# A change to a kernel

A Trainium2 kernel in raw Bass. Each change is traced through the code before it is run; then its result is given, and at the end why.

## The inputs

From the reference program:

~~~python
D_MODEL = 1024
BATCH = 1
SEQ = 256
DEPTH = 2
CHUNK = 64
N_MIXERS = 2
EPS = 1e-6
GDN_QK_HEADS = 8
GDN_V_HEADS = 16
GDN_HEAD_DIM = 128
GDN_QK_WIDTH = GDN_QK_HEADS * GDN_HEAD_DIM
GDN_V_WIDTH = GDN_V_HEADS * GDN_HEAD_DIM
GDN_CONV_CH = 2 * GDN_QK_WIDTH + GDN_V_WIDTH
GDN_IN_WIDTH = GDN_CONV_CH + GDN_V_WIDTH + 2 * GDN_V_HEADS
CONV_WIDTH = 4
FOX_HEADS = 16
FOX_HEAD_DIM = 64
FOX_WIDTH = FOX_HEADS * FOX_HEAD_DIM
FOX_IN_WIDTH = 4 * FOX_WIDTH + FOX_HEADS
Q_BLOCK = 128
N_LAYERS_A = (DEPTH + 1) // 2
N_LAYERS_B = DEPTH // 2
DEPTH_2 = 1
N_HEADS = 16
N_KV_HEADS = 2
GROUP = N_HEADS // N_KV_HEADS
HEAD_DIM = 64
WINDOW = 128
BLOCK = 128
ATTN_SCALE = 1.0 / math.sqrt(HEAD_DIM)
NEG_INF = -1e30
POOL_WINDOWS = (2, 4, 8, 16)
N_POOL_GROUPS = len(POOL_WINDOWS)
POOL_GROUP = 128
POOL_W = N_POOL_GROUPS * POOL_GROUP
Q_W = N_HEADS * HEAD_DIM
KV_W = N_KV_HEADS * HEAD_DIM
IN_W = Q_W + 2 * KV_W + POOL_W + 2 * D_MODEL
PEER_HEADS = 8
N_KEYS = 128
D_KEY = 256
def setup_inputs(seed=0):
    out = dict(first_inputs(seed))
    for name, value in second_inputs(seed + 1).items():
        if name != "x":
            out[name + "_2"] = value
    return out
def setup_inputs(seed=0):
    import zlib
    import numpy as np
    out = dict(_drawn_inputs(seed))
    spreads = {}
    factors = {'b_qn_w': 3.872, 'b_kn_w': 3.876, 'b_in_2': 2.671, 'attn_sinks_2': 6.22}
    for name, (base, spread) in spreads.items():
        noise = np.random.default_rng([zlib.crc32(name.encode()), seed]).standard_normal(out[name].shape)
        drawn = base * np.exp(spread * noise) if base else spread * noise
        out[name] = __import__('jax').numpy.asarray(drawn.astype(out[name].dtype))
    for name, factor in factors.items():
        out[name] = (out[name] * factor).astype(out[name].dtype)
    return out
~~~

## The kernel

This version passes the check below. Parts that the changes do not touch are left out, as marked.

~~~python
from contextlib import ExitStack
import concourse.bass as bass
from concourse import mybir
F32 = mybir.dt.float32
R32 = mybir.dt.float32r
U32 = mybir.dt.uint32
ALU = mybir.AluOpType
ACT = mybir.ActivationFunctionType
AX_X = mybir.AxisListType.X
P = 128
D = 1024
KC = D // P
S = 256
TT = S // P
TW = 256
NEG = -1.0e30
GQ = 8
GV = 16
GCONV = 4096
FH = 16
FD = 64
IN_BLOCKS = 30
# ... lines 23 to 29 stand in the diff
T_BOUT = T_BIN + 16
T_CIN = T_BOUT + 4
T_PUP = T_CIN + 15
# ... lines 33 to 36 left out
def program(nc, x, c, norm_w, ada_w, ada_b, a_w_in, a_conv_w, a_A_log, a_dt_bias, a_norm_w, a_w_out,
# ... lines 38 to 41 left out
    with ctx:
        def sb(name, shape, dt=F32):
            return ctx.enter_context(nc.sbuf_tensor(name, shape, dt))
        def sem(name):
            return ctx.enter_context(nc.semaphore(name))
        AR = sb("arena", [P, 32768])
# ... lines 48 to 53 left out
        CONDR = sb("cond_rows", [P, KC, P])
        def at(off, n, tensor=AR):
            return tensor[:, off:off + n]
        RAW = [at(0, 2048, RAW01), at(2048, 2048, RAW01), at(28672, 2048), at(30720, 2048)]
        RAW = [r.rearrange("p (k n) -> p k n", k=KC) for r in RAW]
        X = at(0, 2048).rearrange("p (a n) -> p a n", a=TT)
        GATE = at(2048, 2048).rearrange("p (l n) -> p l n", l=2)
        BLK = at(4096, 8192).rearrange("p (b t) -> p b t", t=S)
# ... lines 62 to 72 left out
        ones = small(128)
# ... lines 74 to 76 left out
        COLS = small(238)
# ... lines 78 to 85 left out
        MC = small(16)
        MC2 = small(2)
# ... lines 88 to 91 left out
        heads16 = small(3)
        eA = small(1)
# ... lines 94 to 98 left out
        pshare = small(768)
        NGT = pshare[:, 0:32].rearrange("p (c h) -> p c h", c=2)
        BT = pshare[:, 32:64].rearrange("p (c h) -> p c h", c=2)
        EGT = pshare[:, 64:80]
        NBE = pshare[:, 80:96]
        NM = pshare[:, 96:100].rearrange("p (g a) -> p g a", g=2)
        SUMS = pshare[:, 100:104].rearrange("p (g a) -> p g a", g=2)
        ESK = pshare[:, 104:108].rearrange("p (g a) -> p g a", g=2)
# ... lines 107 to 113 stand in the diff
        tile_done = sem("tile_done")
        bank_free = sem("bank_free")
        ada_free = sem("ada_free")
# ... lines 117 to 120 left out
        mod_T, mod_cols, mod_diag, gate_ready = (
            sem("mod_T"), sem("mod_cols"), sem("mod_diag"), sem("gate_ready"))
        x_ready = sem("x_ready")
        nt_ss, nt_ln, nt_rstd, nt_xn, nt_T, nt_h = (
            sem("nt_ss"), sem("nt_ln"), sem("nt_rstd"), sem("nt_xn"), sem("nt_T"), sem("nt_h"))
# ... lines 126 to 134 stand in the diff
            return [sem(f"{name}0"), sem(f"{name}1")]
        h_gb, h_row, h_eg, h_dta, h_dt, h_lt, h_xt, h_xm, h_xT, h_x0, h_vs, h_vT, h_bv, h_kd = (
            sem("h_gb"), sem("h_row"), sem("h_eg"), sem("h_dta"), sem("h_dt"), sem("h_lt"), sem("h_xt"),
            sem("h_xm"), sem("h_xT"), sem("h_x0"), sem("h_vs"), sem("h_vT"), sem("h_bv"), sem("h_kd"))
# ... lines 139 to 163 left out
        block = ctx.enter_context(nc.Block())
        def raw_slot(base, u):
            return (base + u) % 4
# ... lines 167 to 173 stand in the diff
            return 2 * n * stages * i + (2 * n * stage + n * (g + 1) + more)
        def tile_no(base, i, u):
            return 4 * i + (base - N_ADA + u + 1)
        def product_no(base, i, u):
            return tile_no(base, i, u) - (8 if base >= T_BIN else 0)
        def bank(base, u):
            return ps[(base - N_ADA + u) % 2]
        def conv_col(tap, b):
            return COLS[:, tap * 32 + b:tap * 32 + b + 1]
        CW, CN, CB, CP, CMX, CFF, CAN, CQN, CKN, CC = 0, 128, 144, 174, 178, 186, 194, 195, 196, 197
        CADA = 206
        VEC_ROWS = 110
        S1 = at(T0, 128)
# ... lines 187 to 201 left out
        BG = at(T0 + 10752, 512)
        TLY = AR[0:16, T0 + 9984:T0 + 10240]
        TLE = AR[0:16, T0 + 10240:T0 + 10496]
        TLL = AR[0:16, T0 + 10496:T0 + 10752]
# ... lines 206 to 217 left out
        LMASK = at(27648, 1024)
        nm1T = LMASK[:, 0:128]
        lvl = [LMASK[:, 128 * (j + 1):128 * (j + 2)] for j in range(6)]
# ... lines 221 to 226 stand in the diff
        aK, aVS = at(aq + 1536, 256), at(aq + 1792, 256)
        aVP = at(aq + 2048, 512).rearrange("p (a g n) -> p a g n", a=2, g=2)
        aNC = two(at(aq + 2560, 512))
# ... lines 230 to 281 left out
        @block.sync
        def _(sp):
# ... lines 284 to 289 stand in the diff
                src = w[:, bass.ds(col, TW)].rearrange("(k p) n -> p k n", p=P)
                sp.dma_start(RAW[raw_slot(base, u)][:, 0:k, :], src).then_inc(raw_in[raw_slot(base, u)], 16)
            def ada(u):
                load(0, 0, u, ada_w[0], TW * u)
            sp.sem_inc(raw_free, 4)
# ... lines 295 to 298 left out
            for src, n in vec_rows:
                dst = S2[r:r + n, :]
                if len(src.shape) == 3:
                    dst = dst.rearrange("r (q i) -> r q i", q=4)
                sp.dma_start(dst, src).then_inc(vec_in, 16)
                r += n
            for w in (b_qn_w, b_kn_w):
                for half in range(2):
                    sp.dma_start(S2[r:r + 1, half * FD:half * FD + FD], w).then_inc(vec_in, 16)
                r += 1
            sp.dma_start(S2[r:r + 8, :], c.rearrange("a (k p) -> (a k) p", p=P)).then_inc(vec_in, 16)
            sp.dma_start(S2[r + 8:r + 9, :], a_norm_w).then_inc(vec_in, 16)
            r += 9
            for l in range(2):
# ... lines 313 to 327 stand in the diff
            sp.dma_start(TWA, a_w_in[0, :, 6144:6176].rearrange("(k p) n -> p k n", p=P)).then_inc(rows_in, 16)
# ... lines 329 to 345 stand in the diff
            with sp.Fori(0, 4) as i:
                for u in range(4):
                    load(T_BIN, i, u, b_w_in[0], 4 * TW * i + TW * u)
            for u in range(4):
                load(T_BOUT, 0, u, b_w_out[0], TW * u)
            sp.wait_ge(x_ready, 2)
            sp.dma_start(FNW, first_final_w.unsqueeze(0).broadcast_to([P, D])).then_inc(fn_in, 16)
            with sp.Fori(0, 3) as i:
                for u in range(4):
                    load(T_CIN, i, u, w_in[0], 4 * TW * i + TW * u)
            sp.wait_ge(x_ready, 4)
            sp.dma_start(WG, w_pool_grp[0].rearrange("j c d -> c j d")).then_inc(wg_in, 16)
            for u in range(12, 15):
                load(T_CIN, 0, u, w_in[0], TW * u)
            for u in range(4):
                load(T_PUP, 0, u, w_pool_up[0], TW * u, rows=512)
# ... lines 362 to 365 left out
            def load_quads(u):
                sp.wait_ge(lo_ready, T_WQ + u - N_ADA - 3)
                slot = raw_slot(T_WQ, u)
                for q in range(4):
                    src = w_query[0, 256 * q:256 * q + 256, TW * u:TW * u + TW].rearrange("(k i) n -> i k n", i=32)
                    sp.dma_start(RAW[slot][32 * q:32 * q + 32, :, :], src).then_inc(raw_in[slot], 16)
# ... lines 372 to 377 left out
            sp.wait_ge(lo_ready, T_END - N_ADA)
            def load_experts(u, row):
                for q in range(4):
                    src = u_experts[0, row, 256 * q:256 * q + 256].rearrange("(a j) c -> j a c", j=32)
                    sp.dma_start(URAW[u][32 * q:32 * q + 32, :].rearrange("p (a c) -> p a c", a=4), src).then_inc(u_in[u], 16)
# ... lines 383 to 399 left out
        def _(pool):
# ... lines 401 to 451 left out
            for j in range(4):
                src = BLK[:, 10 + j, :]
                for m in range(j + 1):
# ... lines 455 to 458 left out
                    src = dst
# ... lines 460 to 466 left out
        def _(act):
            def exp_and_ln():
                act.preload_act_table_set("natural_log_exp_and_others")
            def hi(base, i, u, k=KC):
                slot = w_slot(base, u)
                act.wait_ge(raw_in[raw_slot(base, u)], raw_count(base, i, u))
                act.wait_ge(tile_done, tile_no(base, i, u))
                act.activation(WHI[:, slot, 0:k, :], RAW[raw_slot(base, u)][:, 0:k, :], ACT.Copy).then_inc(hi_ready, 1)
            def product(base, i, u):
                act.wait_ge(tile_done, tile_no(base, i, u) + 2)
            def split_half(r, half, src, k=KC):
                ks = slice(half * k // 2, (half + 1) * k // 2)
                act.activation(XHI[:, ks, :], src[:, ks, :], ACT.Copy).then_inc(xhi_ready, 1)
# ... lines 480 to 483 left out
            def statistics(r, eps):
# ... lines 485 to 488 left out
                act.activation(lnss, ss, ACT.Ln, scale=1.0 / D, bias=eps).then_inc(nt_ln, 1)
                act.wait_ge(nt_ln, r + 1)
                act.activation(rstd, lnss, ACT.Exp, scale=-0.5).then_inc(nt_rstd, 1)
            def norm(r, scale, shift, eps, used, split):
# ... lines 493 to 496 left out
                for k in range(KC):
                    if k % 2 == 0:
                        act.wait_ge(nt_T, 4 * tr + k // 2 + 1)
                    src = ps[2 + k // 2][:, (k % 2) * S:(k % 2) * S + S]
                    if shift is None:
                        ins = act.activation(H[:, k, :], src, ACT.Copy, scale=scale(k))
                    else:
                        ins = act.activation(H[:, k, :], src, ACT.Identity, scale=scale(k), bias=shift(k))
# ... lines 505 to 508 left out
                        split_half(split, k // (KC // 2), H)
            act.wait_ge(cols_ready, 1)
# ... lines 511 to 530 stand in the diff
            def convolve(i, n):
                hi(T_AIN, i, n + 2)
                product(T_AIN, i, n)
                act.activation(CR[n % 2], bank(T_AIN, n)[:, :], ACT.Copy).then_inc(bank_free, 1)
                act.wait_ge(bank_free, 4 * i + (n + 3))
                for b in range(2):
                    act.activation(CY[n % 2][:, b, :], CR[n % 2][:, b, :], ACT.Copy,
                                   scale=COLS[:, bass.ds(8 * i + (2 * n + b + 96), 1)]).then_inc(cv_y, 1)
# ... lines 539 to 546 left out
            for u in range(8):
                if u < 7:
                    hi(T_AIN + 16, 0, u + 2)
# ... lines 550 to 557 stand in the diff
                act.activation(SQ[g][:, 256:512], BLK[:, bass.ds(j + 8, 1), :], ACT.Square).then_inc(g_sq, 1)
            def norms_a(i, more=True):
                for g in range(2):
                    act.wait_ge(g_norm, 4 * i + (2 * g + 2))
                    act.wait_ge(g_sum, 2 * i + (g + 1))
                    act.activation(RN[g], ps[6 + g][:, :], ACT.Ln, bias=eps6).then_inc(g_ln, 1)
                    if more:
                        squares_a(2 * i + (g + 2), g)
                for g in range(2):
                    act.wait_ge(g_ln, 2 * i + (g + 3))
                    act.activation(RN[g], RN[g], ACT.Exp, scale=-0.5).then_inc(g_rn, 1)
# ... lines 569 to 571 left out
            with act.Fori(0, GQ // 2 - 1) as i:
                norms_a(i)
            norms_a(GQ // 2 - 1, False)
            def values(j):
                for g in range(2):
                    act.activation(VS[g], BLK[:, bass.ds(2 * j + (16 + g), 1), :], ACT.Copy).then_inc(h_vs, 1)
            def heads(i, more=True):
                for g in range(2):
                    act.wait_ge(h_row, nth(i, g))
                    act.activation(QD[g], ps[3 + 2 * g][:, 128:256], ACT.Exp).then_inc(h_eg, 1)
                act.wait_ge(g_k0, i + 1)
                act.activation(K0, ps[6][:, 0:128], ACT.Copy).then_inc(g_k0s, 1)
                for g in range(2):
                    act.wait_ge(h_dta, nth(i, g))
                    for cc in range(2):
                        act.activation(two(DT[g])[:, cc, :], two(DT[g])[:, cc, :], ACT.Exp,
                                       bias=NGT[:, cc, bass.ds(2 * i + g, 1)]).then_inc(h_dt, 1)
                for g in range(2):
                    act.wait_ge(h_vT, nth(i, g))
                    for cc in range(2):
                        act.activation(two(BV[g])[:, cc, :], ps[2 + 2 * g][:, cc * 128:cc * 128 + 128], ACT.Copy,
                                       scale=BT[:, cc, bass.ds(2 * i + g, 1)]).then_inc(h_bv, 1)
                act.wait_ge(g_k0s, i + 1)
                for g in range(2):
                    act.wait_ge(h_dt, nth(i, g, 2))
                    act.activation(KD[g], K0, ACT.Copy, scale=two(DT[g])[:, 0, 127:128]).then_inc(h_kd, 1)
# ... lines 598 to 659 left out
            def attention(i, it0, layer_b, more=True):
                if layer_b and more:
                    squares(i + 1)
                for g in range(2):
# ... lines 664 to 668 left out
                    if not layer_b:
                        act.activation(ESK[:, g, :], NM[:, g, :], ACT.Exp,
                                       bias=sink[:, bass.ds(2 * i + (2 * it0 - 16 + g), 1)]).then_inc(a_sk, 1)
# ... lines 672 to 688 left out
            def project(u0, i, u, func):
                hi(T_CIN + u0, i, u + 1, k=kof(T_CIN + u0 + u + 1) if u0 + u + 1 == 15 else KC)
                product(T_CIN + u0, i, u)
                for b in range(2):
                    blk = 8 * i + (2 * (u0 + u) + b)
                    ins = act.activation(BLK[:, bass.ds(blk, 1), :], bank(T_CIN + u0, u)[:, b * S:b * S + S], func,
                                         bias=COLS[:, bass.ds(blk + CB, 1)])
# ... lines 696 to 713 left out
            for j in range(4):
                act.activation(PO[:, j, :], ps[4 + j // 2][:, (j % 2) * S:(j % 2) * S + S], ACT.Copy,
                               scale=COLS[:, CP + j:CP + j + 1]).then_inc(c_pos, 1)
# ... lines 717 to 801 left out
        def _(v):
            def lo(base, i, u, k=KC):
                slot = w_slot(base, u)
                v.wait_ge(hi_ready, tile_no(base, i, u))
                v.tensor_tensor(WLO[:, slot, 0:k, :], RAW[raw_slot(base, u)][:, 0:k, :],
                                WHI[:, slot, 0:k, :].bitcast(F32), ALU.subtract).then_inc(lo_ready, 1)
# ... lines 808 to 825 left out
            def residual(base, u, l):
                product(base, 0, u)
                cols = slice((u % 4) * TW, (u % 4) * TW + TW)
                if l is not None:
                    v.wait_ge(res_m, pieces[0])
                    r3 = two(RES)
                    v.tensor_tensor(r3, two(bank(base, u)[:, :]), bcast(GATE[:, l, cols], 2), ALU.mult).then_inc(bank_free, 1)
                    v.wait_ge(bank_free, product_no(base, 0, u) + 2)
                    v.tensor_tensor(X[:, :, cols], X[:, :, cols], r3, ALU.add).then_inc(res_m, 1)
                else:
                    v.tensor_tensor(X[:, :, cols], X[:, :, cols], two(bank(base, u)[:, :]), ALU.add).then_inc(bank_free, 1)
# ... lines 837 to 842 left out
            v.sem_inc(ada_free, 2)
# ... lines 844 to 846 left out
            v.tensor_copy(CONDR[:, :, :], condT.unsqueeze(2).broadcast_to([P, KC, P])).then_inc(cond_ready, 1)
            v.wait_ge(x_in, 16)
            v.sem_inc(x_ready, 1)
            norm(0)
            def modulation(l, shift, scale, n):
                bias = COLS[:, CADA + 16 * l:CADA + 16 * l + 16]
                v.tensor_tensor(NSH[:, l, :], shift, bias[:, 0:8], ALU.add).then_inc(mod_cols, 1)
                v.scalar_tensor_tensor(NSC[:, l, :], scale, 1.0, bias[:, 8:16], ALU.add, ALU.add).then_inc(mod_cols, 1)
                v.wait_ge(mod_cols, n + 2)
                v.tensor_tensor(NSC[:, l, :], NSC[:, l, :], COLS[:, CN + 8 * l:CN + 8 * l + 8], ALU.mult).then_inc(mod_cols, 1)
            for n in range(8):
                v.wait_ge(raw_free, 4 + n + 1)
                if n:
                    v.wait_ge(mod_diag, n)
                v.tensor_tensor(DIAG, two(ps[n % 2][:, 0:TW]), bcast(ident, 2), ALU.mult).then_inc(ada_free, 1)
                v.wait_ge(ada_free, n + 3)
                v.tensor_reduce(MC[:, 2 * n:2 * n + 2], DIAG, AX_X, ALU.add).then_inc(mod_diag, 1)
            v.wait_ge(mod_diag, 8)
            v.wait_ge(cols_ready, 1)
            modulation(0, MC[:, 0:8], MC[:, 8:16], 0)
            split_x(0, H)
# ... lines 868 to 877 stand in the diff
            v.wait_ge(mod_cols, 4)
# ... lines 879 to 894 stand in the diff
                    v.wait_ge(cv_y, 8 * i + 2 * u + 2)
                    for n, (tap, b) in enumerate(((2, 0), (2, 1), (1, 0), (1, 1), (0, 0), (0, 1))):
# ... lines 897 to 899 left out
                        v.scalar_tensor_tensor(CY[u % 2][:, b, sh:S], CR[u % 2][:, b, 0:S - sh],
                                               COLS[:, bass.ds(8 * i + (2 * u + b + 32 * tap), 1)],
                                               CY[u % 2][:, b, sh:S], ALU.mult, ALU.add).then_inc(cv_acc, 1)
# ... lines 903 to 912 stand in the diff
            v.sem_inc(g_norm, 4)
            with v.Fori(0, GQ // 2) as i:
# ... lines 915 to 919 left out
            v.wait_ge(g_norm, 4 + 2 * GQ)
            def begin(j):
                v.tensor_scalar(QT.unsqueeze(1), BLK[:, bass.ds(j, 1), :], 1.0, None, ALU.mult).then_inc(g_qk, 1)
                v.tensor_scalar(KT.unsqueeze(1), BLK[:, bass.ds(j + 8, 1), :], 1.0, None, ALU.mult).then_inc(g_qk, 1)
                for g in range(2):
                    v.tensor_scalar(GBh[g], BG, ident[:, bass.ds(2 * j + g, 1)], None, ALU.mult).then_inc(h_gb, 1)
            def heads(i, more=True):
                for g in range(2):
                    v.wait_ge(h_eg, nth(i, g))
                    v.wait_ge(h_out, nth(i, g))
                    v.tensor_tensor(two(DT[g]), two(ps[3 + 2 * g][:, 0:256]), bcast(negu, 2), ALU.add).then_inc(h_dta, 1)
# ... lines 931 to 938 left out
                v.wait_ge(g_qk, 2 * i + 2)
# ... lines 940 to 949 left out
                    v.tensor_tensor(xt, two(LT[g]), bcast(nm1T, 2), ALU.mult).then_inc(h_xm, 1)
                for g in range(2):
# ... lines 952 to 965 stand in the diff
                    for g in range(2):
                        v.wait_ge(h_p, nth(i, g, 1, j, 6))
# ... lines 968 to 973 left out
                for g in range(2):
                    v.wait_ge(h_s3, nth(i, g, 1, 2, 4))
                    v.wait_ge(h_bv, nth(i, g, 2))
                    v.scalar_tensor_tensor(R1[g], ps[3 + 2 * g][:, 0:128], NBE[:, bass.ds(2 * i + g, 1)],
                                           BV[g][:, 128:256], ALU.mult, ALU.add).then_inc(h_og, 1)
# ... lines 979 to 984 left out
                for g in range(2):
                    v.wait_ge(h_og, nth(i, g, 1, 1, 2))
                    zb = ZB[:, bass.ds(2 * i + g, 1), :]
# ... lines 988 to 997 stand in the diff
                for u in range(4):
                    lo(T_AOUT + 4 * kh, 0, u + 1)
            v.wait_ge(tile_done, 32 + 2)
            v.wait_ge(gate_ready, 2)
            for t in range(TT):
                for h in range(2):
                    v.tensor_tensor(RES, ps[2 + 2 * t + h][:, :], GATE[:, 0, h * 512:h * 512 + 512], ALU.mult).then_inc(aout_T, 1)
                    v.wait_ge(aout_T, 2 * t + h + 1)
                    v.tensor_tensor(X[:, t, h * 512:h * 512 + 512], X[:, t, h * 512:h * 512 + 512], RES, ALU.add).then_inc(res_m, 1)
                    v.wait_ge(res_m, 2 * t + h + 1)
# ... lines 1008 to 1015 stand in the diff
            v.wait_ge(tail_T, 2)
            v.tensor_scalar(fY, ps[2][0:16, 0:256], heads16[0:16, 2:3], None, ALU.add).then_inc(b_y, 1)
# ... lines 1018 to 1022 left out
            for cc in range(2):
                v.tensor_tensor_scan(NCB[0:16, cc * 128:cc * 128 + 128], ones[0:16, :], fL[:, cc * 128:cc * 128 + 128],
                                     0.0 if cc == 0 else NCB[0:16, 127:128], ALU.mult, ALU.add).then_inc(b_y, 1)
# ... lines 1026 to 1044 left out
            def attention(i, it0, layer_b, more=True):
# ... lines 1046 to 1056 left out
                for g in range(2):
# ... lines 1058 to 1060 left out
                    else:
                        v.wait_ge(a_sk, nth(i, g, more=2 * (it0 - 8)))
                        v.tensor_tensor(SUMS[:, g, :], SUMS[:, g, :], ESK[:, g, :], ALU.add).then_inc(a_sm, 1)
# ... lines 1064 to 1295 left out
        def _(pe):
            mm = pe.matmul
            x_round = [0]
            def x_halves(kk, k=KC):
                if kk % (k // 2) == 0:
                    pe.wait_ge(x_split, 2 * x_round[0] + kk // (k // 2) + 1)
            def columns_tile(base, i, u, k=KC):
                slot = w_slot(base, u)
                pe.wait_ge(lo_ready, tile_no(base, i, u))
# ... lines 1305 to 1314 left out
            def tokens_tile(base, i, u):
                slot = w_slot(base, u)
                pe.wait_ge(lo_ready, tile_no(base, i, u))
                pe.wait_ge(bank_free, product_no(base, i, u))
                o = bank(base, u)
                for t in range(TT):
                    for kk in range(KC):
                        if t == 0:
                            x_halves(kk)
                        for n, (xx, w) in enumerate(((XHI, WHI), (XLO, WHI), (XHI, WLO))):
                            ins = mm(o[:, t * TW:t * TW + TW], xx[:, kk, t * P:t * P + P], w[:, slot, kk, :],
                                     start=(kk == 0 and n == 0), stop=(kk == KC - 1 and n == 2))
                ins.then_inc(tile_done, 1)
            def norm(r):
                pe.wait_ge(nt_xn, 2 * (r if r < 2 else r - 1) + 2)
                for k in range(KC):
                    for t in range(TT):
                        ins = pe.transpose(ps[2 + k // 2][:, (k % 2) * S + t * P:(k % 2) * S + t * P + P],
                                           XN[:, t, k * P:k * P + P], ident)
                    if k % 2:
# ... lines 1335 to 1342 stand in the diff
            with pe.Fori(0, 2) as i:
                for u in range(4):
                    pe.wait_ge(raw_in[u], 16 * i + 16)
                    pe.wait_ge(ada_free, 4 * i + (u + 1))
                    for kk in range(KC):
# ... lines 1348 to 1360 stand in the diff
            for j in range(2):
                for kk in range(KC):
                    ins = mm(ps[2][0:16, j * 256:j * 256 + 256], TWA[:, kk, 16 * j:16 * j + 16], H[:, kk, :],
                             start=(kk == 0), stop=(kk == KC - 1))
            ins.then_inc(tail_T, 1)
            x_round[0] = 0
# ... lines 1367 to 1383 stand in the diff
                B_ = [ps[3], ps[5]]
                for g in range(2):
                    pe.wait_ge(h_gb, nth(i, g))
                    pe.wait_ge(h_oln, nth(i, g))
                    mm(B_[g][:, :], ones, GBh[g], start=True, stop=True).then_inc(h_row, 1)
                pe.wait_ge(g_qk, 2 * i + 2)
                for cc in range(2):
                    kc = KT[:, cc * 128:cc * 128 + 128]
                    mm(ps[7][:, cc * 128:cc * 128 + 128], kc, kc, start=True, stop=True)
                    ins = mm(ps[7][:, 256 + cc * 128:384 + cc * 128], kc, QT[:, cc * 128:cc * 128 + 128], start=True, stop=True)
                ins.then_inc(g_kk, 1)
                pe.transpose(ps[6][:, 0:128], KT[:, 0:128], ident).then_inc(g_k0, 1)
                for g in range(2):
                    pe.wait_ge(h_vs, nth(i, g))
# ... lines 1398 to 1410 stand in the diff
                    pe.wait_ge(h_xt, nth(i, g))
                    for cc in range(2):
                        ins = pe.transpose(A_[g][:, cc * 128:cc * 128 + 128], XX[g][:, 256 + cc * 128:384 + cc * 128], ident)
                    ins.then_inc(h_xT, 1)
                for j in range(6):
                    for g in range(2):
# ... lines 1417 to 1420 left out
                        for cc in range(2):
                            ins = mm(A_[g][:, cc * 128:cc * 128 + 128], LT[g][:, cc * 128:cc * 128 + 128],
# ... lines 1423 to 1433 left out
                for g in range(2):
                    pe.wait_ge(h_xx, nth(i, g, 1, 5, 6))
                    mm(A_[g][:, 0:128], XX[g][:, 256:384], BV[g][:, 0:128], start=True, stop=True).then_inc(h_s3, 1)
                for g in range(2):
                    pe.wait_ge(h_c3, nth(i, g, 1, 0, 3))
                    pe.wait_ge(h_kd, nth(i, g))
                    mm(A_[g][:, 128:256], KD[g], VN[g][:, 0:128], start=True, stop=True).then_inc(h_s3, 1)
                for g in range(2):
                    pe.wait_ge(h_c3, nth(i, g, 1, 1, 3))
                    mm(B_[g][:, 0:128], KT[:, 128:256], S1h[g], start=True, stop=True).then_inc(h_s3, 1)
                for g in range(2):
                    pe.wait_ge(h_og, nth(i, g, 1, 0, 2))
                    mm(B_[g][:, 128:256], XX[g][:, 384:512], R1[g], start=True, stop=True).then_inc(h_s3, 1)
                for g in range(2):
# ... lines 1448 to 1452 left out
                    mm(A_[g][:, 128:256], VN[g][:, 128:256], AT[g][:, 128:256], start=False, stop=True).then_inc(h_o, 1)
                for g in range(2):
                    pe.wait_ge(h_sq, nth(i, g))
                    mm(B_[g][:, 0:256], ones, SQo[g], start=True, stop=True).then_inc(h_oss, 1)
            for kh in range(2):
                x_round[0] = 1 + kh
                if kh == 0:
                    pe.wait_ge(h_orn, GV)
                for u in range(4):
                    slot = w_slot(T_AOUT, u)
                    pe.wait_ge(lo_ready, tile_no(T_AOUT + 4 * kh, 0, u))
                    for t in range(TT):
                        o = ps[2 + 2 * t + u // 2][:, (u % 2) * TW:(u % 2) * TW + TW]
                        for kk in range(KC):
                            if t == 0:
                                x_halves(kk)
                            for n, (xx, w) in enumerate(((XHI, WHI), (XLO, WHI), (XHI, WLO))):
                                ins = mm(o, xx[:, kk, t * P:t * P + P], w[:, slot, kk, :],
# ... lines 1471 to 1477 stand in the diff
                    columns_tile(T_BIN, i, u)
            for kk in range(KC):
                ins = mm(ps[2][0:16, 0:256], TWB[:, kk, :], H[:, kk, :], start=(kk == 0), stop=(kk == KC - 1))
            ins.then_inc(tail_T, 1)
            pe.wait_ge(b_y, 5)
            def squares(j, first=False):
                pe.wait_ge(a_sq, 2 * j + 2)
                mm(ps[0][:, :], bd64, aSQ, start=True, stop=True).then_inc(a_ss, 1)
# ... lines 1486 to 1659 left out
~~~

## The check

Each version is built for the chip and then run in the instruction-level simulator with its race detector on. The run must end, and the outputs must be finite and agree with the reference within bounds. A version can fail by a data race, a semaphore race, a deadlock, NaN or inf, wrong values, a read of memory that it has not written, or a refusal by the build. The simulator fills memory that was never written with NaN and refuses most reads of bytes that still belong to an earlier tile. The race detector takes semaphore waits and drains, with what follows from them, as order. Queue order serves between TensorE's matmuls and transposes, except in the row-tile case below; on another engine it does not order a compute instruction's write after an earlier compute instruction's read, whatever the distance. It also counts as data races, when nothing orders them, two engines on one PSUM bank and 32-partition quadrant, reads included; two matmuls from different row tiles of one tiling mode into one bank and quadrant; and two Pool instructions in which different Q7 cores both read or both write the same 16 partitions, the cores being counted from each operand's start partition. A wait on an engine's compute instruction covers its earlier compute instructions. Most reads of SBUF or PSUM bytes last written under another tensor's name are refused, padding included.

## Change 1, to the kernel above

~~~diff
--- before.py
+++ after.py
@@ -23,7 +23,7 @@
 PH = 8
 TK = 16
 NK = 128
-N_ADA = 12
+N_ADA = 8
 T_AIN = N_ADA
 T_AOUT = T_AIN + 24
 T_BIN = T_AOUT + 8
@@ -107,7 +107,8 @@
         RC = pshare[:, 108:112].rearrange("p (g a) -> p g a", g=2)
         HKT = pshare.rearrange("p (a t) -> p a t", a=3)
         ps = [ctx.enter_context(nc.psum_tensor(f"ps{b}", [P, 512], F32)) for b in range(8)]
-        x_in, conv_in, vec_in, rows_in = sem("x_in"), sem("conv_in"), sem("vec_in"), sem("rows_in")
+        x_in, vec_in, rows_in, bias_in = sem("x_in"), sem("vec_in"), sem("rows_in"), sem("bias_in")
+        gate_in = sem("gate_in")
         raw_in = [sem(f"raw_in{s}") for s in range(4)]
         raw_free = sem("raw_free")
         hi_ready, lo_ready = sem("hi_ready"), sem("lo_ready")
@@ -126,9 +127,8 @@
         xhi_ready, x_split = sem("xhi_ready"), sem("x_split")
         out_done = sem("out_done")
         cv_y, cv_acc, cv_out = sem("cv_y"), sem("cv_acc"), sem("cv_out")
-        tail_T, tail_sig, tail_y, tail_e, tail_l, tail_g, tail_scan, tail_tr, tail_col, tail_eg, tail_nbe = (
-            sem("tail_T"), sem("tail_sig"), sem("tail_y"), sem("tail_e"), sem("tail_l"), sem("tail_g"),
-            sem("tail_scan"), sem("tail_tr"), sem("tail_col"), sem("tail_eg"), sem("tail_nbe"))
+        tail_T, tail_act, tail_dve, tail_tr, tail_nbe = (
+            sem("tail_T"), sem("tail_act"), sem("tail_dve"), sem("tail_tr"), sem("tail_nbe"))
         g_sq, g_sum, g_ln, g_rn, g_norm, g_qk, g_kk, g_k0, g_k0s, g_kks = (
             sem("g_sq"), sem("g_sum"), sem("g_ln"), sem("g_rn"), sem("g_norm"), sem("g_qk"), sem("g_kk"), sem("g_k0"), sem("g_k0s"), sem("g_kks"))
         def pair(name):
@@ -167,7 +167,8 @@
         def raw_count(base, i, u):
             n = base + u
             quads = 48 * ((n - T_WQ) // 4 + 1) if n >= T_WQ else 0
-            return 16 * i + (16 * (n // 4 + 1) + (16 * GQ if n >= T_AOUT and n % 4 >= 2 else 0) + quads)
+            gates = 16 * (1 + (GQ if n % 4 == 2 else 0)) if n >= T_AOUT else 0
+            return 16 * i + (16 * (n // 4 + 1) + gates + quads)
         def w_slot(base, u):
             return (base - N_ADA + u) % 2
         def nth(i, g, n=1, stage=0, stages=1, more=0):
@@ -221,6 +222,7 @@
         negu = temp(128)
         strict = temp(128)
         DIAG = two(at(26624, 256))
+        GATEW = [at(4096 + 2048 * u, 2048).rearrange("p (k n) -> p k n", k=KC) for u in range(4)]
         aq = T0 + 4096
         aSQ, aRN = at(aq, 512), at(aq + 512, 512)
         aQ = two(at(aq + 1024, 512))
@@ -284,6 +286,8 @@
             def load(base, i, u, w, col, rows=D):
                 if base + u < N_ADA + 4:
                     sp.wait_ge(raw_free, 4 * i + (base + u + 1))
+                elif T_AOUT <= base + u < T_AOUT + 4:
+                    sp.wait_ge(raw_free, N_ADA + 4 + u + 1)
                 else:
                     sp.wait_ge(lo_ready, 4 * i + (base + u - N_ADA - 3))
                 k = rows // P
@@ -313,15 +317,12 @@
                 sp.dma_start(S2[r:r + 16, :], ada_b[l, 0:2 * D].rearrange("(k p) -> k p", p=P)).then_inc(vec_in, 16)
                 r += 16
             assert r == VEC_ROWS
-            sp.dma_start(S1, a_conv_w.rearrange("a i (b p) -> (a i b) p", p=P)).then_inc(conv_in, 16)
+            sp.dma_start(S1, a_conv_w.rearrange("a i (b p) -> (a i b) p", p=P)).then_inc(vec_in, 16)
             sp.dma_start(X, x.rearrange("b (a p) n -> p (b a) n", p=P)).then_inc(x_in, 16)
             ada(2)
             ada(3)
-            with sp.Fori(0, 2) as i:
-                for u in range(4):
-                    load(4, i, u, ada_w[0], 4 * TW * i + TW * (u + 4))
-            for l in range(2):
-                sp.dma_start(GATE[:, l, :], ada_b[l:l + 1, 2 * D:3 * D].broadcast_to([P, D])).then_inc(rows_in, 16)
+            for u in range(4):
+                load(4, 0, u, ada_w[0], TW * (u + 4))
             sp.dma_start(rowf, attn_sinks).then_inc(rows_in, 16)
             for j, v in enumerate((a_A_log, a_dt_bias, b_f_bias)):
                 sp.dma_start(heads16[0:16, j:j + 1], v.rearrange("a h -> h a")).then_inc(rows_in, 16)
@@ -329,17 +330,26 @@
             sp.dma_start(TWB, b_w_in[0, :, 4096:4112].rearrange("(k p) n -> p k n", p=P)).then_inc(rows_in, 16)
             for u in range(4):
                 load(T_AIN, 0, u, a_w_in[0], TW * u)
+            for l in range(2):
+                sp.dma_start(GATE[:, l, :], ada_b[l:l + 1, 2 * D:3 * D].broadcast_to([P, D])).then_inc(bias_in, 16)
             with sp.Fori(0, 5) as i:
                 for u in range(4):
                     load(T_AIN + 4, i, u, a_w_in[0], 4 * TW * i + TW * (u + 4))
+            for u in range(4):
+                sp.wait_ge(lo_ready, T_AOUT - N_ADA - 3 + u)
+                src = ada_w[0][:, 2 * D + TW * u:2 * D + TW * u + TW]
+                sp.dma_start(RAW[u], src.rearrange("(k p) n -> p k n", p=P)).then_inc(raw_in[u], 16)
             for u in range(2):
                 load(T_AOUT, 0, u, a_w_out[0, 0:D, :], TW * u)
-            sp.wait_ge(lo_ready, T_AOUT - N_ADA)
             with sp.Fori(0, GQ) as i:
-                sp.wait_ge(raw_free, i + (4 + N_ADA))
+                sp.wait_ge(raw_free, i + (8 + N_ADA))
                 sp.dma_start(RAW[2], ada_w[1][:, bass.ds(TW * i, TW)].rearrange("(k p) n -> p k n", p=P)).then_inc(raw_in[2], 16)
-                sp.dma_start(RAW[3][:, :, 0:P], ada_w[1][:, bass.ds(P * i + 2 * D, P)].rearrange("(k p) n -> p k n", p=P)).then_inc(raw_in[3], 16)
-            sp.wait_ge(raw_free, 4 + N_ADA + GQ)
+            sp.wait_ge(raw_free, 8 + N_ADA + GQ)
+            sp.wait_ge(g_qk, 2 * GQ)
+            sp.wait_ge(h_vs, GV)
+            for u in range(4):
+                src = ada_w[1][:, 2 * D + TW * u:2 * D + TW * u + TW]
+                sp.dma_start(GATEW[u], src.rearrange("(k p) n -> p k n", p=P)).then_inc(gate_in, 16)
             for kh in range(2):
                 for u in range(2 if kh == 0 else 0, 4):
                     load(T_AOUT + 4 * kh, 0, u, a_w_out[0, kh * D:(kh + 1) * D, :], TW * u)
@@ -511,20 +521,20 @@
             act.activation(condT, COLS[:, CC:CC + 8], ACT.Silu).then_inc(cond_ready, 1)
             exp_and_ln()
             norm(0, lambda k: NSC[:, 0, k:k + 1], lambda k: NSH[:, 0, k:k + 1], eps6, 0, 0)
-            act.wait_ge(rows_in, 16 * 8)
+            act.wait_ge(rows_in, 16 * 6)
             act.activation(eA[0:16, :], heads16[0:16, 0:1], ACT.Exp)
             hi(T_AIN, 0, 0)
             hi(T_AIN, 0, 1)
             act.wait_ge(masks_a, 1)
             act.wait_ge(tail_T, 1)
-            act.activation(BG[0:16, 256:512], ps[2][0:16, 0:256], ACT.Sigmoid).then_inc(tail_sig, 1)
+            act.activation(BG[0:16, 256:512], ps[2][0:16, 0:256], ACT.Sigmoid).then_inc(tail_act, 1)
             exp_and_ln()
-            act.wait_ge(tail_y, 1)
-            act.activation(TLL, TLY, ACT.Abs).then_inc(tail_e, 1)
-            act.wait_ge(tail_e, 1)
-            act.activation(TLE, TLL, ACT.Exp, scale=-1.0).then_inc(tail_e, 1)
-            act.wait_ge(tail_e, 2)
-            act.activation(TLL, TLE, ACT.Ln, bias=ones[0:16, 0:1]).then_inc(tail_l, 1)
+            act.wait_ge(tail_dve, 1)
+            act.activation(TLL, TLY, ACT.Abs).then_inc(tail_act, 1)
+            act.wait_ge(tail_act, 2)
+            act.activation(TLE, TLL, ACT.Exp, scale=-1.0).then_inc(tail_act, 1)
+            act.wait_ge(tail_act, 3)
+            act.activation(TLL, TLE, ACT.Ln, bias=ones[0:16, 0:1]).then_inc(tail_act, 1)
             def silu(i, n):
                 act.wait_ge(cv_acc, 24 * i + (6 * n + 6))
                 act.activation(BLK[:, bass.ds(8 * i + 2 * n, 2), :], CY[n % 2], ACT.Silu).then_inc(cv_out, 1)
@@ -550,8 +560,8 @@
                 product(T_AIN + 16, 0, u)
                 act.activation(ZB[:, 2 * u:2 * u + 2, :], bank(T_AIN, u)[:, :], ACT.Silu).then_inc(bank_free, 1)
             exp_and_ln()
-            act.wait_ge(tail_col, 2)
-            act.activation(EGT, NGT[:, 1, :], ACT.Exp, scale=-1.0).then_inc(tail_eg, 1)
+            act.wait_ge(tail_dve, 7)
+            act.activation(EGT, NGT[:, 1, :], ACT.Exp, scale=-1.0).then_inc(tail_act, 1)
             act.wait_ge(cv_out, 16)
             def squares_a(j, g):
                 act.activation(SQ[g][:, 0:256], BLK[:, bass.ds(j, 1), :], ACT.Square).then_inc(g_sq, 1)
@@ -868,10 +878,11 @@
             lo(T_AIN, 0, 0)
             lo(T_AIN, 0, 1)
             v.wait_ge(mod_T, 1)
-            v.wait_ge(rows_in, 16 * 8)
-            for h in range(2):
-                v.tensor_tensor(GATE[:, 0, 512 * h:512 * h + 512], GATE[:, 0, 512 * h:512 * h + 512], ps[6 + h][:, :],
-                                ALU.add).then_inc(gate_ready, 1)
+            v.wait_ge(rows_in, 16 * 6)
+            def gates(l, banks):
+                for h in range(2):
+                    v.tensor_tensor(GATE[:, l, 512 * h:512 * h + 512], GATE[:, l, 512 * h:512 * h + 512], banks[h][:, :],
+                                    ALU.add).then_inc(gate_ready, 1)
             v.tensor_copy(sink, ps[5][:, 0:16])
             v.tensor_scalar(nsink, ps[5][:, 0:16], -1.0, None, ALU.mult)
             v.memset(qn2, 0.0).then_inc(mod_cols, 1)
@@ -879,16 +890,16 @@
             for g in range(2):
                 rows = slice(64 * g, 64 * g + 64)
                 v.tensor_scalar(qn2[rows, g:g + 1], COLS[rows, CQN:CQN + 1], FD ** -0.5, None, ALU.mult)
-            v.wait_ge(tail_sig, 1)
-            v.tensor_scalar(TLY, ps[2][0:16, 256:512], heads16[0:16, 1:2], None, ALU.add).then_inc(tail_y, 1)
-            v.wait_ge(tail_l, 1)
-            v.scalar_tensor_tensor(TLE, TLY, 0.0, TLL, ALU.max, ALU.add).then_inc(tail_g, 1)
-            v.wait_ge(tail_g, 1)
-            v.tensor_scalar(TLY, TLE, eA[0:16, 0:1], -1.0, ALU.mult, ALU.mult).then_inc(tail_g, 1)
-            v.wait_ge(tail_g, 2)
+            v.wait_ge(tail_act, 1)
+            v.tensor_scalar(TLY, ps[2][0:16, 256:512], heads16[0:16, 1:2], None, ALU.add).then_inc(tail_dve, 1)
+            v.wait_ge(tail_act, 4)
+            v.scalar_tensor_tensor(TLE, TLY, 0.0, TLL, ALU.max, ALU.add).then_inc(tail_dve, 1)
+            v.wait_ge(tail_dve, 2)
+            v.tensor_scalar(TLY, TLE, eA[0:16, 0:1], -1.0, ALU.mult, ALU.mult).then_inc(tail_dve, 1)
+            v.wait_ge(tail_dve, 3)
             for cc in range(2):
                 v.tensor_tensor_scan(BG[0:16, cc * 128:cc * 128 + 128], ones[0:16, :], TLY[:, cc * 128:cc * 128 + 128],
-                                     0.0, ALU.mult, ALU.add).then_inc(tail_scan, 1)
+                                     0.0, ALU.mult, ALU.add).then_inc(tail_dve, 1)
             with v.Fori(0, 4) as i:
                 for u in range(4):
                     lo(T_AIN, i, u + 2)
@@ -903,10 +914,10 @@
             for u in range(7):
                 lo(T_AIN + 16, 0, u + 2)
             v.wait_ge(tail_tr, 1)
-            v.tensor_scalar(pshare[:, 0:32], ps[3][:, 0:32], -1.0, None, ALU.mult).then_inc(tail_col, 1)
-            v.tensor_copy(pshare[:, 32:64], ps[3][:, 32:64]).then_inc(tail_col, 1)
-            v.wait_ge(tail_col, 2)
-            v.wait_ge(tail_eg, 1)
+            v.tensor_scalar(pshare[:, 0:32], ps[3][:, 0:32], -1.0, None, ALU.mult).then_inc(tail_dve, 1)
+            v.tensor_copy(pshare[:, 32:64], ps[3][:, 32:64]).then_inc(tail_dve, 1)
+            v.wait_ge(tail_dve, 7)
+            v.wait_ge(tail_act, 5)
             v.scalar_tensor_tensor(NBE, BT[:, 1, :], -1.0, EGT, ALU.mult, ALU.mult).then_inc(tail_nbe, 1)
             v.wait_ge(masks_a, 1)
             v.wait_ge(tail_nbe, 1)
@@ -952,14 +963,12 @@
                     v.wait_ge(h_xm, nth(i, g, 1, 2, 3))
                     xt = two(XX[g][:, 256:512])
                     v.tensor_tensor(xt, xt, bcast(ident, 2), ALU.add).then_inc(h_xt, 1)
-                v.wait_ge(raw_free, i + (4 + N_ADA + 1))
+                v.wait_ge(raw_free, i + (8 + N_ADA + 1))
                 v.tensor_tensor(DIAG, two(ps[0][:, 0:TW]), bcast(ident, 2), ALU.mult).then_inc(ada_free, 1)
-                v.wait_ge(ada_free, 2 * i + 11)
+                v.wait_ge(ada_free, i + 11)
                 v.tensor_reduce(MC2, DIAG, AX_X, ALU.add).then_inc(mod_diag, 1)
-                v.wait_ge(mod_diag, i + 9)
-                v.tensor_scalar(MC[:, bass.ds(2 * i, 2)], MC2, 1.0, None, ALU.mult)
-                part = GATE[:, 1, bass.ds(P * i, P)]
-                v.tensor_tensor(part, part, ps[1][:, 0:P], ALU.add).then_inc(ada_free, 1)
+                v.wait_ge(mod_diag, 2 * i + 9)
+                v.tensor_scalar(MC[:, bass.ds(2 * i, 2)], MC2, 1.0, None, ALU.mult).then_inc(mod_diag, 1)
                 for g in range(2):
                     v.wait_ge(h_x0, nth(i, g))
                 for j in range(6):
@@ -988,10 +997,13 @@
                     v.tensor_tensor(zb, OS[g].unsqueeze(1), zb, ALU.mult).then_inc(h_out, 1)
             v.sem_inc(h_out, 2)
             begin(0)
+            v.wait_ge(bias_in, 32)
+            v.wait_ge(raw_free, 8 + N_ADA)
+            gates(0, ps[0:2])
             with v.Fori(0, GQ - 1) as i:
                 heads(i)
             heads(GQ - 1, False)
-            v.wait_ge(ada_free, 10 + 2 * GQ)
+            v.wait_ge(mod_diag, 8 + 2 * GQ)
             modulation(1, MC[:, 0:8], MC[:, 8:16], 4)
             for kh in range(2):
                 split_x(1 + kh, ZB[:, 8 * kh:8 * kh + 8, :])
@@ -1008,8 +1020,12 @@
             v.sem_inc(x_ready, 1)
             norm(1)
             split_x(3, H)
-            with v.Fori(0, 4) as i:
-                for u in range(4):
+            for u in range(4):
+                lo(T_BIN, 0, u + 1)
+            v.wait_ge(raw_free, 8 + N_ADA + GQ + 4)
+            gates(1, ps[6:8])
+            with v.Fori(0, 3) as i:
+                for u in range(4, 8):
                     lo(T_BIN, i, u + 1)
             v.memset(NCB, 0.0)
             v.memset(at(aq + 2048, 512), 0.0)
@@ -1335,8 +1351,7 @@
                         ins.then_inc(nt_T, 1)
             pe.sem_inc(tile_done, 2)
             pe.wait_ge(const_ready, 1)
-            pe.wait_ge(conv_in, 16)
-            pe.wait_ge(vec_in, 16 * 14)
+            pe.wait_ge(vec_in, 16 * 15)
             pe.transpose(ps[2][:, 0:128], S1, ident)
             pe.transpose(ps[2][:, 128:128 + VEC_ROWS], S2[0:VEC_ROWS, :], ident[0:VEC_ROWS, 0:VEC_ROWS]).then_inc(cols_T, 1)
             pe.wait_ge(cond_ready, 2)
@@ -1348,13 +1363,7 @@
                         ins = mm(ps[u % 2][:, 0:TW], CONDR[:, kk, :], RAW[u][:, kk, :], start=(kk == 0), stop=(kk == KC - 1))
                     ins.then_inc(raw_free, 1)
             norm(0)
-            for u in range(4):
-                pe.wait_ge(raw_in[u], 48)
-                for kk in range(KC):
-                    ins = mm(ps[6 + u // 2][:, (u % 2) * TW:(u % 2) * TW + TW], CONDR[:, kk, :], RAW[u][:, kk, :],
-                             start=(kk == 0), stop=(kk == KC - 1))
-                ins.then_inc(raw_free, 1)
-            pe.wait_ge(rows_in, 16 * 8)
+            pe.wait_ge(rows_in, 16 * 6)
             pe.wait_ge(ada_free, 10)
             pe.wait_ge(nt_h, KC)
             mm(ps[5][:, 0:16], ones[0:1, :], rowf, start=True, stop=True).then_inc(mod_T, 1)
@@ -1367,17 +1376,24 @@
             with pe.Fori(0, 6) as i:
                 for u in range(4):
                     columns_tile(T_AIN, i, u)
-            pe.wait_ge(tail_sig, 1)
-            pe.wait_ge(tail_scan, 2)
+            pe.wait_ge(tail_act, 1)
+            pe.wait_ge(tail_dve, 5)
             for j in range(4):
                 ins = pe.transpose(ps[3][:, 16 * j:16 * j + 16], BG[0:16, j * 128:j * 128 + 128], ident[0:16, 0:16])
             ins.then_inc(tail_tr, 1)
             pe.wait_ge(bank_free, 2 + T_AOUT - N_ADA)
-            with pe.Fori(0, GQ // 2) as i:
+            def gate_rows(w, bank, u):
+                for kk in range(KC):
+                    ins = mm(bank[:, (u % 2) * TW:(u % 2) * TW + TW], CONDR[:, kk, :], w[:, kk, :],
+                             start=(kk == 0), stop=(kk == KC - 1))
+                ins.then_inc(raw_free, 1)
+            for i in range(GQ // 2):
                 for g in range(2):
                     pe.wait_ge(g_sq, 4 * i + (2 * g + 2))
                     pe.wait_ge(g_ln, 2 * i + (g + 1))
                     mm(ps[6 + g][:, :], ones, SQ[g], start=True, stop=True).then_inc(g_sum, 1)
+                pe.wait_ge(raw_in[i], 16 * (T_AOUT // 4 + 1))
+                gate_rows(RAW[i], ps[i // 2], i)
             pe.wait_ge(tail_nbe, 1)
             with pe.Fori(0, GQ) as i:
                 A_ = [ps[2], ps[4]]
@@ -1398,13 +1414,11 @@
                     for cc in range(2):
                         ins = pe.transpose(A_[g][:, cc * 128:cc * 128 + 128], VS[g][:, cc * 128:cc * 128 + 128], ident)
                     ins.then_inc(h_vT, 1)
-                pe.wait_ge(raw_in[2], 16 * i + 16 * ((T_AOUT - 2) // 4 + 2))
-                pe.wait_ge(raw_in[3], 16 * i + 16 * ((T_AOUT - 1) // 4 + 2))
-                pe.wait_ge(ada_free, 2 * i + 10)
+                pe.wait_ge(raw_in[2], 16 * i + 16 * (T_AOUT // 4 + 2))
+                pe.wait_ge(ada_free, i + 10)
+                pe.wait_ge(gate_ready, 2)
                 for kk in range(KC):
-                    mm(ps[0][:, 0:TW], CONDR[:, kk, :], RAW[2][:, kk, :], start=(kk == 0), stop=(kk == KC - 1))
-                for kk in range(KC):
-                    ins = mm(ps[1][:, 0:P], CONDR[:, kk, :], RAW[3][:, kk, 0:P], start=(kk == 0), stop=(kk == KC - 1))
+                    ins = mm(ps[0][:, 0:TW], CONDR[:, kk, :], RAW[2][:, kk, :], start=(kk == 0), stop=(kk == KC - 1))
                 ins.then_inc(raw_free, 1)
                 for g in range(2):
                     pe.wait_ge(h_bv, nth(i, g, 2))
@@ -1471,7 +1485,11 @@
                                          start=(kh == 0 and u % 2 == 0 and kk == 0 and n == 0),
                                          stop=(kh == 1 and kk == KC - 1 and n == 2), skip_group_check=True)
                     ins.then_inc(tile_done, 1)
+            pe.wait_ge(gate_in, 64)
+            for u in range(3):
+                gate_rows(GATEW[u], ps[6 + u // 2], u)
             norm(1)
+            gate_rows(GATEW[3], ps[7], 3)
             x_round[0] = 3
             with pe.Fori(0, 4) as i:
                 for u in range(4):
~~~

### Trace

1. Hunks in order.
- `N_ADA` 12 to 8: T_AIN=8, T_AOUT=32, T_BIN=40; raw slots keep their phase (both multiples of 4).
- Semaphores: `conv_in` removed, `bias_in` and `gate_in` added; the `tail_*` set folded into `tail_T`, `tail_act`, `tail_dve`, `tail_tr`, `tail_nbe`.
- `raw_count`: new `gates` term for n >= T_AOUT. `GATEW`: four 2048-column views of AR from 4096 to 12288, over BLK.
- `load`: T_AOUT tiles 0 to 3 now wait on `raw_free`.
- SP: S1 counts on `vec_in`; only 8 ada tiles before T_AIN; gate bias on `bias_in`; gate columns of layer 0 loaded into RAW[0..3] after T_AIN; the GQ loop loads only RAW[2]; GATEW loads on `gate_in`.
- ACT and DVE: `rows_in` 6 and tail renames; `gates` called later; `ada_free` and `mod_diag` recounted; T_BIN `lo` loop split.
- PE: gate matmuls of layer 0 into ps[0..1] inside the norms loop, those of layer 1 into ps[6..7] around `norm(1)`.

2. Startup counts. `vec_in` gains S1, so PE's 15 is 14 plus 1. `rows_in` has rowf, three heads16 columns, TWA and TWB: six, matching `16 * 6`. RAW for the first 8 ada tiles: `sem_inc(raw_free, 4)` plus 8 matmul groups gives 12. `load(4, 0, u)` waits 5+u, met by tile u. T_AIN tiles 0 to 3 wait 9+u, met by ada tile 4+u. These match.

3. Tail semaphores. `tail_act` is incremented only by ACT: Sigmoid 1, Abs 2, Exp 3, Ln 4, EGT 5. `tail_dve` only by DVE: TLY 1, TLE 2, TLY 3, scans 4 and 5, columns 6 and 7. Waits 1/2/3 and 7 on ACT, 1 to 5 and 7 on DVE, and 1 and 5 on PE each name the intended producer. One incrementing engine per semaphore, on compute instructions alone, leaves no ambiguity.

4. `raw_in` arithmetic. Each slot gets 2 ada loads and 6 T_AIN loads, so 128 after T_AIN. The gate load brings 144, and PE's `16 * (T_AOUT // 4 + 1)` is 144. The next T_AOUT load of slots 0, 1 and 3 brings 160; `raw_count` gives 16*9+16=160. Slot 2 has eight more loads: 128+16+128+16=288, and 144+16*9=288. The GQ loop waits 160+16i on slot 2. All agree.

5. Are the gate loads safe over the T_AIN tiles? SP waits `lo_ready` 21+u. Tile T_AIN+20+u has tile_no 21+u and slot u, and `lo` itself waits `hi_ready`, so both readers are finished. Closed for memory order.

6. When can T_AOUT tile 0 be loaded? `load(T_AOUT, 0, 0)` has base+u=32, not below 12, so it takes the new branch: `sp.wait_ge(raw_free, N_ADA + 4 + u + 1)` is 13. `raw_free` stands at 12 after the ada tiles. The 13th comes from `gate_rows(RAW[0], ps[0], 0)` on PE, at the end of trip i=0 of the norms loop.

7. Who needs T_AOUT tile 0, and when? The question is whether a consumer sits ahead of those gate matmuls. ACT's Z loop is unchanged: `for u in range(8): if u < 7: hi(T_AIN + 16, 0, u + 2)`.
- u=0: base 24, index 2, n=26, slot 2, an ordinary T_AIN tile.
- u=5: n=31, slot 3, the last T_AIN tile, `raw_count` 128.
- u=6: index 8, n=32, which is T_AOUT tile 0. `raw_slot` is 0, and `raw_count(24, 0, 8)` is 16*9 + 16 = 160.
So ACT waits `raw_in[0] >= 160` at u=6. The gate load alone gives 144, so only the T_AOUT load of step 6 meets it.

8. What does PE need before `gate_rows(RAW[0], ...)`? The PE queue has, first, `pe.wait_ge(bank_free, 2 + T_AOUT - N_ADA)`, that is 26. The initial credit is 2 (tile u=0 needs product_no 1, the count runs 2 ahead) and each of the 24 T_AIN tiles adds one when its bank is copied out. The copies for Z tiles u=6 and u=7 are the `act.activation(ZB[:, 2 * u:2 * u + 2, :], ...).then_inc(bank_free, 1)` lines, and in trip u=6 the `hi` call stands before that activation. ACT blocked in `hi` leaves `bank_free` at 24, so PE stops at 26.

9. Could another path free it? Past that wait PE also has `pe.wait_ge(g_sq, 4 * i + (2 * g + 2))`, 2 and then 4 on the first trip. `squares_a`, the printed producer of `g_sq`, is defined after the Z loop and its Square activations follow it in the ACT queue. ACT, the Trainium skill's TensorE page says, is strict FIFO, so nothing later slips past the blocked `hi`.

10. Does another increment of `raw_free` exist? Printed ones are SP's initial 4, the ada loop, `gate_rows`, and the GQ loop matmuls, which come after the norms loop on PE. None precedes the gate rows after 12. Another increment of `raw_in[0]`? SP issues in order: gate loads, then `load(T_AOUT, 0, 0)`, where it is stopped. DVE has `lo(T_AIN + 16, 0, 8)` at u=6 of `range(7)`, waiting `hi_ready` 25, so it waits on ACT as well.

11. The old version for comparison: T_AOUT tile 0 waited on `lo_ready` alone, which its own T_AIN predecessor supplied, so the early prefetch in the Z loop was harmless. The new gate load takes slot 0 between the two, and its release lies behind the very instruction that waits for the slot.

12. Remaining places, briefly. `ada_free` in heads: 10 before, PE waits i+10, DVE i+11, one increment each trip. `mod_diag` 2i+9, ending 24 against `8 + 2 * GQ` = 24. ps[0] is protected by `gate_ready` 2 on PE before the heads matmul. Layer-1 `gates` waits `raw_free` 28 = 4+8+4+8+4. T_BIN `lo` covers indices 1 to 4, then 4i+5 to 4i+8 up to 16, as before. GATEW spans BLK exactly and SP waits `g_qk` 16 and `h_vs` 16 first. Whether an omitted line reads BLK later is not shown, and execution does not get that far.

13. Weighing. No race or missing write turned up among the accesses before the Z loop. The cycle is certain on every schedule: ACT at u=6 waits `raw_in[0]` 160, SP waits `raw_free` 13, PE waits `bank_free` 26 (and then `g_sq`), both of which ACT supplies only later. The forecast is a hang with ACT, SP, PE and DVE all waiting.

Verdict before the run: it deadlocks (chance of passing: 3 in 100).

### Result

The version deadlocked.

~~~text
DeadlockException: Deadlock detected!
simulate(): machine quiescent with 10 timeline(s) still parked — deadlock:
  Core 0: ACT waits for SP, SP waits for PE, PE waits for ACT.
  The program has branches, so an instruction said to be still to come may never run.
  Core 0: ACT is stuck at I-948 (EventSemaphore, just before kernel.py:484): raw_in0 (Sem105) is 144 and must be >= 160. SP I-154 (DMACopy, kernel.py:295) would add 16, but SP is stuck at it; 16 more instructions would add to it.
  Core 0: SP is stuck at I-154 (DMACopy, kernel.py:295): raw_free (Sem109) is 12 and must be >= 13. PE I-4864 (Matmult, kernel.py:1387) would add 1, but comes 11 instructions after I-4851, where PE is stuck; 8 more instructions would add to it.
  Core 0: PE is stuck at I-4851 (EventSemaphore, just before kernel.py:1394): bank_free (Sem113) is 24 and must be >= 26. ACT I-951 (Activation, kernel.py:561) would add 1, but comes 2 instructions after I-948, where ACT is stuck; 48 more instructions would add to it.
  Core 0: DVE is stuck at I-2695 (TensorTensor, kernel.py:816): hi_ready (Sem110) is 24 and must be >= 25. ACT I-949 (Activation, kernel.py:484) would add 1, but comes 1 instruction after I-948, where ACT i
~~~

## Trying a fix

Steps 7 to 10 found it: ACT holds `raw_in0` at 144 of 160 in `hi` for T_AOUT tile 0, SP `raw_free` at 12 of 13, PE `bank_free` at 24 of 26. That tile's `hi` and `lo` must follow the norms loops, leaving the gate rows' banks untouched.

~~~diff
--- before.py
+++ after.py
@@ -556,5 +556,5 @@
             silu(0, 15)
             for u in range(8):
-                if u < 7:
+                if u < 6:
                     hi(T_AIN + 16, 0, u + 2)
                 product(T_AIN + 16, 0, u)
@@ -583,4 +583,5 @@
                 norms_a(i)
             norms_a(GQ // 2 - 1, False)
+            hi(T_AOUT, 0, 0)
             def values(j):
                 for g in range(2):
@@ -912,5 +913,5 @@
                                                COLS[:, bass.ds(8 * i + (2 * u + b + 32 * tap), 1)],
                                                CY[u % 2][:, b, sh:S], ALU.mult, ALU.add).then_inc(cv_acc, 1)
-            for u in range(7):
+            for u in range(6):
                 lo(T_AIN + 16, 0, u + 2)
             v.wait_ge(tail_tr, 1)
@@ -930,4 +931,5 @@
                     v.tensor_tensor(k, k, RN[g][:, 256:512].unsqueeze(1), ALU.mult).then_inc(g_norm, 1)
             v.wait_ge(g_norm, 4 + 2 * GQ)
+            lo(T_AOUT, 0, 0)
             def begin(j):
                 v.tensor_scalar(QT.unsqueeze(1), BLK[:, bass.ds(j, 1), :], 1.0, None, ALU.mult).then_inc(g_qk, 1)
~~~

ACT now frees both banks and feeds the norms, so PE reaches the gate rows, `raw_free` becomes 13 and SP loads the tile. It stays the 25th split on both engines, with `raw_in[0]` 160 and slot 0, so no count moves. The printed counts of the heads and T_BIN agree. The remaining risk is memory first reached now: `GATEW` over BLK beside the left-out place of XN, or a left-out wait on `lo_ready` 25. Chance of passing: 76 in 100.

The patched version passed the check.

The run confirms that the cycle is gone and that the left-out readers of BLK and `lo_ready` do no harm in the simulator; the patched version was not run on a chip. The patch cures the fault and keeps every load of the change. It gives up the split of T_AOUT tile 0 beside the Z loop, on ACT and on DVE. Moving PE's gate rows ahead of its `bank_free` wait, into other banks, is a possible other place, untried.

## Why change 1 failed

A blocked wait holds all that follows it on its queue: the message counts the releasing instructions as still to come behind the blocked ones, and the Trainium skill's TensorE page calls ScalarE strict FIFO. Before the change, T_AOUT tile 0 waited only on `lo_ready`, which its T_AIN predecessor supplied. The waits are real semaphores, so a chip would likely hang too; not run.

The trace in hindsight. The forecast was right, by the right cause. Steps 6 to 10 decided it, and they hold. The initial `bank_free` credit of 2 in step 8 was inferred, its increment standing in left-out lines; the message's 24 confirms it. Step 12's doubt about later readers of BLK under GATEW was left open by hidden lines; the patched version leaves GATEW alone and passed, so the simulator raised no objection there.

To carry over. When a change puts an extra load into a rotating buffer slot, find the earliest prefetch of the next tile in that slot, and check that the load's release does not stand behind work that the prefetching engine does only afterwards.
